# A change to a kernel

A Trainium2 kernel in raw Bass. Each change is traced through the code before it is run; then its result is given, and at the end why.

## The inputs

From the reference program:

~~~python
D_MODEL = 1024
BATCH = 1
SEQ = 1024
DEPTH = 2
DEC_BATCH = 8
DEC_SEQ = 1
PAST_LEN = 512
PAGE_SIZE = 128
N_A_LAYERS = DEPTH // 2
N_B_LAYERS = DEPTH - N_A_LAYERS
CHUNK = 128
CM_EXPAND = 2
CM_WIDTH = CM_EXPAND * D_MODEL
CM_GROUPS = 8
CM_GROUP_DIM = CM_WIDTH // CM_GROUPS
FA_HEAD_DIM = 64
FA_HEADS = D_MODEL // FA_HEAD_DIM
FA_WIDTH = FA_HEADS * FA_HEAD_DIM
Q_BLOCK = 128
DEEPNORM_ALPHA = (2.0 * DEPTH) ** 0.25
DEEPNORM_BETA = (8.0 * DEPTH) ** -0.25
FORGET_BIAS_INIT = 2.0
LN_EPS = 1e-5
kernel_name = 'hybrid_gmlp_fox_yoco_step'
~~~

The reference program's inputs, by name, type and shape:

~~~text
x_prompt: float32 [1, 1024, 1024]
x_sample: float32 [8, 1, 1024]
c_prompt: float32 [1, 1024]
c_sample: float32 [8, 1024]
cache_k: float32 [40, 128, 16, 64]
cache_v: float32 [40, 128, 16, 64]
cache_logf: float32 [40, 128, 16]
page_table: int32 [8, 4]
w_ada: float32 [2, 1024, 3072]
b_ada: float32 [2, 3072]
ln_g: float32 [2, 1024]
ln_b: float32 [2, 1024]
cm_w_in: float32 [1, 1024, 6144]
cm_b_in: float32 [1, 6144]
cm_ln_v_g: float32 [1, 2048]
cm_ln_v_b: float32 [1, 2048]
cm_w_s: float32 [1, 8, 128, 128]
cm_b_s: float32 [1, 8, 128]
cm_w_out: float32 [1, 2048, 1024]
cm_b_out: float32 [1, 1024]
kv_w: float32 [1024, 2064]
kv_b: float32 [2064]
fa_w_in: float32 [1, 1024, 2048]
fa_b_in: float32 [1, 2048]
fa_w_out: float32 [1, 1024, 1024]
fa_b_out: float32 [1, 1024]
~~~

## The kernel

This version passes the check below. Parts that the changes do not touch are left out, as marked.

~~~python
from contextlib import ExitStack
import concourse.bass as bass
from concourse import mybir
F32 = mybir.dt.float32
F32R = mybir.dt.float32r
BF16 = mybir.dt.bfloat16
I32 = mybir.dt.int32
ACT = mybir.ActivationFunctionType
ALU = mybir.AluOpType
AX = mybir.AxisListType
P = 128
D = 1024
KB = D // P
T = 1024
TT = T // P
NS = 8
TA = T + NS
TH = TA // 3
W = 2 * D
WB = W // P
H = 16
HD = 64
NP = 4
PAST = NP * P
HALF = 512
ALPHA = 4.0 ** 0.25
EPS = 1e-5
SCALE = HD ** -0.5
MASKED = -1e30
U_V, U_ZU, U_OUT, U_F, U_B, U_FA = 0, WB, 3 * WB, 4 * WB, 4 * WB + 1, 4 * WB + 1 + 4 * KB
U_FS = U_FA + KB
N_UNITS = U_FS
COLS = {}
# ... lines 34 to 38 left out
N_COLS = _n
def wait(eng, sem, value):
    if isinstance(value, int) and value <= 0:
        return
    eng.wait_ge(sem, value)
def settle(eng, sem):
    eng.sem_inc(sem, 1)
def trunk(nc, units, w_ada0, w_ada, c_t, x_t, cols_d, ws_t, bs_row, ln_rows, table, cache_k, cache_v, cache_f,
          y_out, ys_out, k_out, v_out, f_out, kqv_s_out, vn_out):
    ctx = ExitStack()
    with ctx:
        sems = {}
        def S(name):
            if name not in sems:
                sems[name] = ctx.enter_context(nc.semaphore(name))
            return sems[name]
        BASE = 16512
        R1 = BASE
        R2 = R1 + 2 * KB * TA * 4
        RW = R2 + WB * TA * 4
        R3 = RW + 6 * 4096
        RC = R3 + 45216
        def at(name, shape, dt, offset):
            return nc.alloc_sbuf_tensor_at(name, shape, dt, offset=offset)
        const_end = [RC]
        def const(name, shape, dt=F32):
            n = 1
            for s in shape[1:]:
                n *= s
            t = at(name, shape, dt, const_end[0])
            const_end[0] += (n * (2 if dt == BF16 else 4) + 31) // 32 * 32
            assert const_end[0] <= 229368
            return t
# ... lines 72 to 79 left out
        V = at("V", [P, WB, TT, P], F32, R2 + 512)
# ... lines 81 to 130 left out
        PZ = at("PZ", [P, NP, NS, P], F32, R1 + 32768)
# ... lines 132 to 153 left out
        mT = const("mT", [P, 48, 9])
        scT = const("scT", [P, KB, 9])
        one_p = const("one_p", [P, KB])
        xS = const("xS", [P, KB, NS])
# ... lines 158 to 161 left out
        rS = const("rS", [P, KB, NS])
        x1S = const("x1S", [P, KB, 9])
        hS = const("hS", [P, KB, 9])
# ... lines 165 to 195 left out
        def col(name, i=None):
            a, n = COLS[name]
            return cols[:, a:a + n] if i is None else cols[:, a + i:a + i + 1]
        def col_at(name, i):
            a, _ = COLS[name]
            return cols[:, bass.ds(a + i, 1)] if not isinstance(i, int) else col(name, i)
        def wide(ap, n):
            return ap.rearrange("p (a o) -> p a o", o=1).broadcast_to([ap.shape[0], ap.shape[1], n])
        def over(ap, n):
            return ap.rearrange("p (o b) -> p o b", o=1).broadcast_to([ap.shape[0], n, ap.shape[1]])
        ps = [ctx.enter_context(nc.psum_tensor(f"bank{i}{i + 1}", [P, 2, 512], F32)) for i in (0, 2, 4, 6)]
        def bank(b):
            return ps[b // 2][:, b % 2, :]
        SUMS = {1: 3, 2: 7, 3: 4}
        def pair(n):
            return ps[n][:, :, :].rearrange("p a b -> p (a b)")
        def third(s, t):
            return bank(3 * s + t)[:, 0:TH]
        def thirds(eng_op, s, sb, *rest):
            for t in range(3):
                last = eng_op(t, third(s, t), sb[:, t * TH:(t + 1) * TH], *rest)
            return last
        scr_x = nc.dram_tensor("scr_x", [KB, P, T], F32, kind="Internal").ap()
        scr_c = nc.dram_tensor("scr_c", [H, T], F32, kind="Internal").ap()
        scr_q = nc.dram_tensor("scr_q", [NS, D], F32, kind="Internal").ap()
        block = ctx.enter_context(nc.Block())
        @block.sync
        def _(sp):
# ... lines 224 to 232 left out
            sp.dma_start(ptab[:, :], table).then_inc(S("table_in"), 16)
            def load(u, slot, i=None):
                wait(sp, S("lo_ready"), u - 1)
                sp.dma_start(raw[:, slot, :, :], units[u, :, :, :]).then_inc(S(f"raw_in{slot}"), 16)
            load(0, 0)
            load(1, 1)
            with sp.Fori(0, WB // 2 - 1) as i:
                for s in range(2):
                    load(2 * i + 2 + s, s)
            for j in range(1):
                for s in range(2):
                    load(U_ZU + s, s)
                for s in range(2):
                    if s == 0:
                        sp.wait_ge(S("v_norm"), 1)
                    sp.dma_start(ada_ring[:, s, :, :], w_ada[s, :, :, :]).then_inc(S(f"ada_ring_in{s}"), 16)
            with sp.Fori(1, WB) as j:
                for s in range(2):
                    load(U_ZU + 2 * j + s, s)
                for s in range(2):
                    sp.wait_ge(S("ada_used"), 2 * j - 1 + s)
                    sp.dma_start(ada_ring[:, s, :, :], w_ada[2 * j + s, :, :, :])\
                      .then_inc(S(f"ada_ring_in{s}"), 16)
            for b in range(KB):
                for s in range(2):
                    load(U_OUT + 2 * b + s, s)
                if b == 0:
                    sp.wait_ge(S("y_split"), WB)
                if b >= 2:
                    sp.wait_ge(S("r_ready"), b - 1)
                sp.dma_start(xb[:, b % 2, :], x_t[:, b, 0:T]).then_inc(S(f"xb_in{b % 2}"), 16)
            load(U_F, 0)
            def load_b(m, s):
                wait(sp, S("mm"), 3 * m - 5)
                if isinstance(m, int) and m == 1:
                    sp.wait_ge(S("f_mm"), 1)
                settle(sp, S("settled"))
                load(U_B + m, s)
            for m in range(4):
                load_b(m, (m + 1) % 2)
# ... lines 273 to 275 left out
            for b in range(KB):
                if b == 0:
                    sp.wait_ge(S("mm"), 12 * KB - 5)
                if b == 1:
                    sp.wait_ge(S("mm"), 12 * KB - 2)
                load(U_FA + b, (U_FA + b) % 2)
                if b == 0:
                    sp.wait_ge(S("v_hl"), KB)
# ... lines 284 to 302 left out
            sp.wait_ge(S("ys_ready"), 1)
            sp.dma_start(ys_out, rS[:, :, :]).then_inc(S("ys_out"), 16)
            sp.wait_ge(S("ys_out"), 16)
        @block.gpsimd
# ... lines 307 to 330 left out
            def norm_v(j, s):
                wait(pool, S("spatial_done"), j - 1)
                pool.wait_ge(S("v_norm"), 1)
                g.tensor_tensor(vcur[:, s, :, :], V[:, j, :, :], wide(vr[:, :], P), ALU.mult).then_inc(S("vcur_mul"), 1)
                pool.wait_ge(S("vcur_mul"), j + 1)
                g.tensor_tensor(vcur[:, s, :, :], vcur[:, s, :, :], wide(vnm[:, :], P), ALU.add)\
                    .then_inc(S("vcur_ready"), 1)
# ... lines 338 to 354 left out
            def load_c(j, h):
                pool.dma_start(ckb[:, h, :], scr_c[bass.ds(2 * j + h, 1), :].broadcast_to([P, T])
                               if not isinstance(j, int) else scr_c[2 * j + h:2 * j + h + 1, :].broadcast_to([P, T]))\
                    .then_inc(S(f"ckb_in{h}"), 16)
            def store_kv(j, par):
                pool.wait_ge(S("evac"), 12 * j + 3)
                wait(pool, S("k_out"), 16 * j)
                g.tensor_tensor(kf[:, :], kq_hi[:, par, 0, :].bitcast(F32), kq_lo[:, par, 0, :].bitcast(F32), ALU.add)\
                    .then_inc(S("kf_ready"), 1)
                pool.wait_ge(S("kf_ready"), j + 1)
                pool.dma_start(k_out[j, :, :], kf[:, :]).then_inc(S("k_out"), 16)
                pool.wait_ge(S("evac"), 12 * j + 9)
                settle(pool, S("settled"))
                pool.dma_start(v_out[j, :, :], vT[:, :]).then_inc(S("v_out"), 16)
# ... lines 369 to 372 left out
            def phase(j, par):
                store_kv(j + 1, 1 - par)
                for h in range(2):
                    pool.wait_ge(S("nl_ready"), 16 * j + 15 + h)
                    load_c(j + 1, h)
# ... lines 378 to 385 left out
            def load_set(cache, b, s):
                for p in range(NP):
                    page = pool.value_load(ptab[0:1, bass.ds(b * NP + p, 1)], min_val=0, max_val=cache_k.shape[0] - 1)
                    pool.dma_start(pages[:, s, p, :], cache[bass.ds(page, 1), :, :].rearrange("a p c -> p (a c)"))\
                        .then_inc(S(f"pages_in{s}"), 16)
            def load_f(b):
                for p in range(NP):
                    page = pool.value_load(ptab[0:1, bass.ds(b * NP + p, 1)], min_val=0, max_val=cache_f.shape[0] - 1)
                    pool.dma_start(fpg[:, p, b, :], cache_f[bass.ds(page, 1), :, :].rearrange("a p h -> p (a h)"))\
                        .then_inc(S("fpg_in"), 16)
            def load_q(b, s):
                wait(pool, S("qk_prod"), NP * (b - 1))
                settle(pool, S("settled"))
                row = scr_q[b:b + 1, :] if isinstance(b, int) else scr_q[bass.ds(b, 1), :]
                pool.dma_start(qbs[s][:, :], row.broadcast_to([P, D])).then_inc(S(f"qb_in{s}"), 16)
# ... lines 401 to 430 left out
        def _(act):
            A = nc.scalar.activation
            def hi(u, slot, n, free="hl_used", value=None):
                act.wait_ge(S(f"raw_in{slot}"), 16 * n)
                wait(act, S(free), u - 1 if value is None else value)
                A(w_hi[:, slot, :, :], raw[:, slot, :, :], ACT.Copy).then_inc(S("hi_ready"), 1)
            def hi_scaled(u, slot, n, free, value):
                act.wait_ge(S(f"raw_in{slot}"), 16 * n)
                wait(act, S(free), value)
                for k in range(KB):
                    last = A(w_hi[:, slot, k, :], raw[:, slot, k, :], ACT.Copy, scale=one_p[:, k:k + 1])
                last.then_inc(S("hi_ready"), 1)
# ... lines 443 to 445 left out
            A(h_hi[:, :, T:TA], hsf[:, :, :], ACT.Copy).then_inc(S("hs_hi"), 1)
            hi(0, 0, 1)
            for k in range(KB):
                act.wait_ge(S("hf_ready"), k + 1)
                A(h_hi[:, k, 0:T], tmps[k % 2][:, 0:T], ACT.Copy).then_inc(S("h_hi_ready"), 1)
            def gelu_v(j, s):
                act.wait_ge(S("hl_used"), U_V + j + 1)
                wait(act, S("v_tr"), j - 1)
                wait(act, S("v_s"), j - 1)
                for t in range(3):
                    last = A(tmps[s][:, t * TH:(t + 1) * TH], third(s, t), ACT.Gelu_apprx_tanh,
                             bias=col_at("b_in", WB + j))
                last.then_inc(S("v_act"), 1)
            act.wait_ge(S("h_ready"), KB)
            for j in range(2):
                hi(j + 1, (j + 1) % 2, (j + 1) // 2 + 1)
                gelu_v(j, j % 2)
            with act.Fori(1, WB // 2) as i:
                for s in range(2):
                    hi(2 * i + s + 1, 1 - s, i + 1 + s)
                    gelu_v(2 * i + s, s)
            act.wait_ge(S("v_var"), 1)
            A(vr[:, :], vr[:, :], ACT.Sqrt).then_inc(S("v_sqrt"), 1)
            def sqrt_s(n):
                act.wait_ge(S("s_var"), n)
                A(rsd[:, :], rsd[:, :], ACT.Sqrt).then_inc(S("s_sqrt"), 1)
            sqrt_s(1)
            def act_zu(j):
                hi(U_ZU + 2 * j + 1, 1, WB // 2 + j + 1)
                act.wait_ge(S("hl_used"), U_ZU + 2 * j + 1)
                wait(act, S("y_ready"), j)
                for t in range(3):
                    last = A(tmp0[:, t * TH:(t + 1) * TH], third(0, t), ACT.Tanh, bias=hbz[:, bass.ds(j, 1)], scale=0.5)
                last.then_inc(S("z_th"), 1)
                hi(U_ZU + 2 * j + 2, 0, WB // 2 + j + 2)
                act.wait_ge(S("ada_used"), 2 * j + 2)
                for t in range(3):
                    last = A(tmp1[:, t * TH:(t + 1) * TH], third(1, t), ACT.Gelu_apprx_tanh, bias=col_at("b_in", j))
                last.then_inc(S("u_act"), 1)
            act.wait_ge(S("v_tr"), WB)
            act.wait_ge(S("v_s"), WB)
            act_zu(0)
            with act.Fori(1, WB) as j:
                act_zu(j)
            for k in range(WB):
                if k == 0:
                    act.wait_ge(S("y_ready"), WB)
                    act.wait_ge(S("ada_used"), 2 * WB)
                wait(act, S("y_lo_ready"), k - 1)
                A(y_tmp[:, k % 2, :], yT[:, k, :], ACT.Copy).then_inc(S("y_tmp_ready"), 1)
                if k == 2:
                    hi(U_OUT + 1, 1, U_OUT // 2 + 1)
            for b in range(KB):
                for s in range(2):
                    u = U_OUT + 2 * b + s + 1
                    if u > U_OUT + 1:
                        hi(u, u % 2, u // 2 + 1)
                if b == 0:
                    act.wait_ge(S("gate_ready"), 1)
                act.wait_ge(S("hl_used"), U_OUT + 2 * b + 2)
                wait(act, S("r_ready"), b)
                for t in range(3):
                    last = A(fg[:, t * TH:(t + 1) * TH], third(b % 2, t), ACT.Identity,
                             bias=gb[:, b:b + 1], scale=g1[:, b:b + 1])
                last.then_inc(S("fg_ready"), 1)
            def layer_norm_act(t, n0, dst, free):
                act.wait_ge(S("ln_var"), n0 + t + 1)
                A(lr[:, t % 2:t % 2 + 1], lr[:, t % 2:t % 2 + 1], ACT.Sqrt).then_inc(S("ln_sqrt"), 1)
                act.wait_ge(S("ln_stat"), n0 + t + 1)
                wait(act, S(free), t - 1)
                A(dst, pair(t % 2), ACT.Identity, bias=lnm[:, t % 2:t % 2 + 1], scale=lr[:, t % 2:t % 2 + 1])\
                    .then_inc(S("ln_hat"), 1)
            def x1_hi(t):
                act.wait_ge(S("x1f_ready"), t + 1)
                if t == 0:
                    act.wait_ge(S("hl_used"), U_OUT + 2 * KB)
                A(x_hi[:, :, t * P:(t + 1) * P], x1f[:, t % 2, :, :], ACT.Copy).then_inc(S("x1_hi"), 1)
            def split_hi(j, q):
                u = U_B + 4 * j + q
                n = 2 * j + (U_B + q) // 2 + 1
                free = ("hl_used", u - 1) if isinstance(j, int) and 4 * j + q < 2 else ("mm", 12 * j + 3 * q - 3)
                (hi_scaled if q in (1, 3) else hi)(u, (U_B + q) % 2, n, *free)
            split_hi(0, 0)
            sqrt_s(2)
            for t in range(TT):
                layer_norm_act(t, 0, xhat[:, t % 2, :, :].rearrange("p a b -> p (a b)"), "ln1_back")
                if t >= 1:
                    x1_hi(t - 1)
            x1_hi(TT - 1)
            act.wait_ge(S("f_abs"), 1)
            A(fe[:, :], fe[:, :], ACT.Exp, scale=-1.0).then_inc(S("f_exp"), 1)
            act.wait_ge(S("f_exp"), 1)
            A(fe[:, :], fe[:, :], ACT.Ln, bias=1.0).then_inc(S("f_ln"), 1)
            def evac_hi(j, q, half, par):
                act.wait_ge(S("mm"), 12 * j + 3 * q + half + 2)
                src = bank((q + half + 1) % 2)
# ... lines 542 to 556 left out
            def v_hi(j):
                act.wait_ge(S("vt_done"), j + 1)
                wait(act, S("pv_done"), 16 * j)
                A(Vhl[:, :, :, 0, :], pair(2).rearrange("p (t h d) -> p t h d", t=TT, h=2), ACT.Copy)\
                    .then_inc(S("v_hi"), 1)
            def pt_high(j, i):
                nk = i // 2 + 1
                act.wait_ge(S("t_done"), 16 * j + i + 1)
                wait(act, S("pv_done"), 16 * j + i)
                A(pt_hi[:, 0:nk, :], pair(2)[:, 0:nk * P], ACT.Copy).then_inc(S("pt_hi"), 1)
            def exp(j, i):
                nk = i // 2 + 1
                act.wait_ge(S("nl_ready"), 16 * j + i + 1)
                wait(act, S("rcp_ready"), 16 * j + max(i - 1, 0))
                A(prob[:, 0:nk * P], prob[:, 0:nk * P], ACT.Exp, bias=nmin[:, i % 2:i % 2 + 1], scale=-1.0,
                  accum_out=rsum[:, i % 2:i % 2 + 1]).then_inc(S("p_ready"), 1)
            def o_part(j, i):
                act.wait_ge(S("pv_done"), 16 * j + i + 1)
                act.wait_ge(S("rcp_ready"), 16 * j + i + 1)
                wait(act, S("o_evac"), 16 * j + i)
                A(otmp[:, :], bank(6 + i % 2)[:, HD:2 * HD], ACT.Copy, scale=rcp[:, i % 2:i % 2 + 1])\
                    .then_inc(S("otmp_ready"), 1)
# ... lines 579 to 585 left out
            HALVES = {2: (0, 0), 5: (0, 1), 7: (1, 0), 10: (1, 1), 13: (2, 0), 15: (2, 1)}
# ... lines 587 to 631 left out
        def _(dve):
            v = nc.vector
            chain = [0]
            def link(ins):
                chain[0] += 1
                ins.then_inc(S("dve_chain"), 1)
                dve.wait_ge(S("dve_chain"), chain[0])
            def lo(u, slot):
                dve.wait_ge(S("hi_ready"), u + 1)
                v.tensor_tensor(w_lo[:, slot, :, :], raw[:, slot, :, :], w_hi[:, slot, :, :].bitcast(F32), ALU.subtract)\
                    .then_inc(S("lo_ready"), 1)
            def lo_scaled(u, slot):
                dve.wait_ge(S("hi_ready"), u + 1)
                for k in range(KB):
                    last = v.scalar_tensor_tensor(w_lo[:, slot, k, :], raw[:, slot, k, :], one_p[:, k:k + 1],
                                                  w_hi[:, slot, k, :].bitcast(F32), ALU.mult, ALU.subtract)
                last.then_inc(S("lo_ready"), 1)
# ... lines 649 to 664 left out
            link(v.tensor_tensor(hsf[:, :, :], hsf[:, :, :], xT[:, :, T:TA], ALU.mult))
            v.tensor_tensor(hsf[:, :, :], hsf[:, :, :], mT[:, 0:8, 0:NS], ALU.add).then_inc(S("hs_ready"), 1)
            dve.wait_ge(S("hs_hi"), 1)
            v.tensor_tensor(h_lo[:, :, T:TA], hsf[:, :, :], h_hi[:, :, T:TA].bitcast(F32), ALU.subtract)
            lo(0, 0)
            def h_low(k):
                dve.wait_ge(S("h_hi_ready"), k + 1)
                v.tensor_tensor(h_lo[:, k, 0:T], tmps[k % 2][:, 0:T], h_hi[:, k, 0:T].bitcast(F32), ALU.subtract)\
                    .then_inc(S("h_ready"), 1)
# ... lines 674 to 688 left out
            def store_v(j, s):
                dve.wait_ge(S("v_act"), j + 1)
                v.tensor_copy(vS[:, j, :], tmps[s][:, T:TA]).then_inc(S("v_s"), 1)
                dve.wait_ge(S("v_tr"), j + 1)
                v.tensor_copy(V[:, j, :, :], pair(3).rearrange("p (t c) -> p t c", c=P)).then_inc(S("v_stored"), 1)
            def stats(jq):
                dve.wait_ge(S("v_stored"), 4 * jq + 4)
                for t in range(TT):
                    last = v.bn_stats(vstat[:, t, jq, :], V[:, 4 * jq:4 * jq + 4, t, :])
                return last
# ... lines 699 to 711 left out
            v.scalar_tensor_tensor(vnm[:, :], mv[:, :, 0], -1.0, vr[:, :], ALU.mult, ALU.mult).then_inc(S("v_norm"), 1)
            def sample_norm(n, x, nb, gname, g0, bname, out):
                link(v.tensor_reduce(red[:, :], x.rearrange("p b n -> p n b"), AX.X, ALU.add))
                v.tensor_scalar(red[:, :], red[:, :], 1.0 / (nb * P), None, ALU.mult).then_inc(S("s_sum"), 1)
                dve.wait_ge(S("s_mm"), 2 * n - 1)
                link(v.tensor_copy(mean[:, :], bank(SUMS[n])[:, 0:NS]))
                link(v.tensor_tensor(out, x, over(mean[:, :], nb), ALU.subtract))
                link(v.tensor_tensor(sq[:, 0:nb, :], out, out, ALU.mult))
                link(v.tensor_reduce(red[:, :], sq[:, 0:nb, :].rearrange("p b n -> p n b"), AX.X, ALU.add))
                v.tensor_scalar(red[:, :], red[:, :], 1.0 / (nb * P), None, ALU.mult).then_inc(S("s_sum"), 1)
                dve.wait_ge(S("s_mm"), 2 * n)
                v.tensor_scalar(rsd[:, :], bank(SUMS[n])[:, 0:NS], EPS, None, ALU.add).then_inc(S("s_var"), 1)
                dve.wait_ge(S("s_sqrt"), n)
                link(v.reciprocal(rsd[:, :], rsd[:, :]))
                link(v.tensor_tensor(out, out, over(rsd[:, :], nb), ALU.mult))
                a, b = COLS[gname][0] + g0, COLS[bname][0] + g0
                link(v.tensor_tensor(out, out, wide(cols[:, a:a + nb], NS), ALU.mult))
                return v.tensor_tensor(out, out, wide(cols[:, b:b + nb], NS), ALU.add)
            link(sample_norm(1, vS[:, :, :], WB, "v_g", 0, "v_b", vnS[:, :, :]))
            link(v.tensor_tensor(sgS[:, :, :], vnS[:, :, :], wide(col("w_s00"), NS), ALU.mult))
            v.tensor_tensor(sgS[:, :, :], sgS[:, :, :], wide(col("b_s0"), NS), ALU.add).then_inc(S("vn_s"), 1)
            def dve_zu(j):
                lo(U_ZU + 2 * j + 1, 1)
                dve.wait_ge(S("z_th"), j + 1)
                v.tensor_scalar(tmp0[:, :], tmp0[:, :], 1.0, None, ALU.add).then_inc(S("z_th1"), 1)
# ... lines 737 to 743 left out
                v.scalar_tensor_tensor(sgm[:, :, :], pair(3).rearrange("p (t c) -> p t c", c=P), col_at("v_g", j),
                                       Cst[:, bass.ds(j, 1), :].broadcast_to([P, TT, P]), ALU.mult, ALU.add)\
                    .then_inc(S("sgm_ready"), 1)
                lo(U_ZU + 2 * j + 2, 0)
                dve.wait_ge(S("u_act"), j + 1)
                dve.wait_ge(S("z_silu"), j + 1)
                v.tensor_tensor(tmp0[:, :], tmp0[:, :], tmp1[:, :], ALU.mult).then_inc(S("uz_ready"), 1)
                v.tensor_tensor(mT[:, bass.ds(16 + 2 * j, 2), :], bank(5)[:, 360:378].rearrange("p (a n) -> p a n", n=9),
                                cols[:, bass.ds(16 + 2 * j, 2)].rearrange("p (a o) -> p a o", o=1).broadcast_to([P, 2, 9]),
                                ALU.add).then_inc(S("ada_ev"), 1)
# ... lines 754 to 762 left out
                dve_zu(j)
            for k in range(WB):
                dve.wait_ge(S("y_tmp_ready"), k + 1)
                if k == 0:
                    dve.wait_ge(S("hl_used"), U_OUT)
                v.tensor_tensor(y_lo[:, k, :], yT[:, k, :], y_tmp[:, k % 2, :].bitcast(F32), ALU.subtract)\
                    .then_inc(S("y_lo_ready"), 1)
                dve.wait_ge(S("y_lo_ready"), k + 1)
                v.tensor_copy(y_hi[:, k, :], yT[:, k, :]).then_inc(S("y_split"), 1)
                if k == 2:
                    lo(U_OUT + 1, 1)
            def gates(layer, bname):
                a = 24 * layer + 16
                link(v.tensor_scalar(g1[:, :], mT[:, a:a + 8, 8], 1.0, None, ALU.add))
                v.tensor_scalar(gS[:, :, :], mT[:, a:a + 8, 0:NS], 1.0, None, ALU.add)
                link(v.tensor_tensor(gb[:, :], g1[:, :], col(bname), ALU.mult))
            dve.wait_ge(S("ada_ev"), WB)
            gates(0, "b_out")
            v.tensor_scalar(one_p[:, :], mT[:, 32:40, 8], 1.0, None, ALU.add).then_inc(S("gate_ready"), 1)
            for b in range(KB):
                for s in range(2):
                    u = U_OUT + 2 * b + s + 1
                    if u > U_OUT + 1:
                        lo(u, u % 2)
                dve.wait_ge(S("fg_ready"), b + 1)
                dve.wait_ge(S(f"xb_in{b % 2}"), 16 * (b // 2 + 1))
                v.tensor_scalar(rS[:, b, :], bank(3 * (b % 2) + 2)[:, TH - NS:TH], col("b_out", b), None, ALU.add)
                v.scalar_tensor_tensor(rT[:, b, :], xb[:, b % 2, :], ALPHA, fg[:, 0:T], ALU.mult, ALU.add)\
                    .then_inc(S("r_ready"), 1)
            dve.wait_ge(S("r_ready"), KB)
            def residual_s(x):
                link(v.tensor_tensor(rS[:, :, :], rS[:, :, :], gS[:, :, :], ALU.mult))
                link(v.scalar_tensor_tensor(rS[:, :, :], x, ALPHA, rS[:, :, :], ALU.mult, ALU.add))
            residual_s(xS[:, :, :])
            link(sample_norm(2, rS[:, :, :], KB, "ln_g", 0, "ln_b", x1S[:, :, 0:NS]))
            v.tensor_copy(x1S[:, :, 8], mT[:, 24:32, 8])
            v.tensor_copy(hS[:, :, 8], mT[:, 24:32, 8])
            link(v.tensor_scalar(hS[:, :, 0:NS], mT[:, 32:40, 0:NS], 1.0, None, ALU.add))
            link(v.tensor_tensor(hS[:, :, 0:NS], hS[:, :, 0:NS], x1S[:, :, 0:NS], ALU.mult))
            v.tensor_tensor(hS[:, :, 0:NS], hS[:, :, 0:NS], mT[:, 24:32, 0:NS], ALU.add).then_inc(S("s_in"), 1)
            def layer_norm_stats(t, n0):
                dve.wait_ge(S("ln_tr"), n0 + t + 1)
                for h in range(2):
                    last = v.bn_stats(lst[:, h, :], ps[t % 2][:, h, :])
                link(last)
                wait(dve, S("ln_hat"), n0 + t - 1)
                link(v.bn_aggr(lmv[:, t % 2, :], lst[:, :, :].rearrange("p a b -> p (a b)")))
                v.tensor_scalar(lr[:, t % 2:t % 2 + 1], lmv[:, t % 2, 1:2], EPS, None, ALU.add)\
                    .then_inc(S("ln_var"), 1)
                dve.wait_ge(S("ln_sqrt"), n0 + t + 1)
                link(v.reciprocal(lr[:, t % 2:t % 2 + 1], lr[:, t % 2:t % 2 + 1]))
                v.scalar_tensor_tensor(lnm[:, t % 2:t % 2 + 1], lmv[:, t % 2, 0:1], -1.0, lr[:, t % 2:t % 2 + 1],
                                       ALU.mult, ALU.mult).then_inc(S("ln_stat"), 1)
            def x1_back(t):
                dve.wait_ge(S("ln1_back"), t + 1)
                if t >= 2:
                    dve.wait_ge(S(f"scr_x_out{t % 2}"), 16 * (t // 2))
                    dve.wait_ge(S("x1_hi"), t - 1)
                    dve.wait_ge(S("x1_ready"), t - 1)
                for k in range(KB):
                    last = v.tensor_scalar(x1f[:, t % 2, k, :], pair(2 + t % 2)[:, k * P:(k + 1) * P],
                                           col("ln_g", k), col("ln_b", k), ALU.mult, ALU.add)
                last.then_inc(S("x1f_ready"), 1)
            def x1_lo(t):
                dve.wait_ge(S("x1_hi"), t + 1)
                v.tensor_tensor(x_lo[:, :, t * P:(t + 1) * P], x1f[:, t % 2, :, :],
                                x_hi[:, :, t * P:(t + 1) * P].bitcast(F32), ALU.subtract).then_inc(S("x1_ready"), 1)
            def split_lo(j, q):
                (lo_scaled if q in (1, 3) else lo)(U_B + 4 * j + q, (U_B + q) % 2)
            for t in range(TT):
                layer_norm_stats(t, 0)
                if t == 2:
                    split_lo(0, 0)
                if t >= 1:
                    x1_back(t - 1)
                if t >= 2:
                    x1_lo(t - 2)
            x1_back(TT - 1)
            x1_lo(TT - 2)
            x1_lo(TT - 1)
            dve.wait_ge(S("f_mm"), 1)
            for half in range(2):
                v.tensor_scalar(fp[:, half * HALF:(half + 1) * HALF], bank(half)[0:H, :], cols[0:H, COLS["b_f"][0]:COLS["b_f"][0] + 1],
                                None, ALU.add)
            v.tensor_scalar(fp[:, T:TA], bank(2)[0:H, 0:NS], cols[0:H, COLS["b_f"][0]:COLS["b_f"][0] + 1], None, ALU.add)\
# ... lines 848 to 859 left out
            def evac_s(j, q):
                dve.wait_ge(S("mm"), 12 * j + 3 * q + 1)
                v.tensor_scalar(kqvzS[:, q, j, :], bank(q % 2)[:, 0:9], col_at("b_kqvz", q * KB + j), None, ALU.add)\
                    .then_inc(S("evac"), 1)
                if q == 3:
                    dve.wait_ge(S("evac"), 12 * j + 3 * q + 1)
                    wait(dve, S("ev_hi"), 6 * j)
                    v.tensor_scalar(hbz2[:, :], kqvzS[:, 3, j, 8:9], 0.5, None, ALU.mult).then_inc(S("hbz_ready"), 1)
            EV = {0: 0, 1: 2, 3: 4}
            def evac_lo(j, q, half, par):
# ... lines 870 to 881 left out
                elif q == 1:
                    v.scalar_tensor_tensor(kq_lo[:, par, 1, cs], src, kqvzS[:, 1, j, 8:9],
                                           kq_hi[:, par, 1, cs].bitcast(F32), ALU.add, ALU.subtract).then_inc(S("evac"), 1)
                else:
                    wait(dve, S("zs_done"), 2 * j + half)
                    if isinstance(j, int) and j == 0:
                        for t in range(2):
                            dve.wait_ge(S(f"scr_x_out{t}"), 16 * TT // 2)
# ... lines 890 to 893 left out
            def v_lo(j):
                dve.wait_ge(S("v_hi"), j + 1)
                v.tensor_tensor(Vhl[:, :, :, 1, :], pair(2).rearrange("p (t h d) -> p t h d", t=TT, h=2),
                                Vhl[:, :, :, 0, :].bitcast(F32), ALU.subtract).then_inc(S("v_hl"), 1)
            def tok(n, dst, src):
                dve.wait_ge(S("tok_mm"), n)
                v.tensor_copy(dst[:, :], pair(src)[0:NS, :]).then_inc(S("tok_ready"), 1)
            def score(n):
                b, p = divmod(n, NP)
                if n == 0:
                    dve.wait_ge(S("k_out"), 16 * KB)
                if p == 0:
                    dve.wait_ge(S(f"pages_in{b % 2}"), 16 * NP * (b // 2 + 1))
                    dve.wait_ge(S(f"qb_in{b % 2}"), 16 * (b // 2 + 1))
                v.tensor_tensor(pages[:, b % 2, p, :], pages[:, b % 2, p, :], qbs[b % 2][:, :], ALU.mult)\
                    .then_inc(S("qk_prod"), 1)
                dve.wait_ge(S("qk_prod"), n + 1)
                last = v.tensor_reduce(scol[:, p, b, :], pages[:, b % 2, p, :].rearrange("p (h d) -> p h d", d=HD), AX.X, ALU.add)
                if p == NP - 1:
                    last.then_inc(S("pages_used"), 1)
            EARLY = 13
            def logits(j, i):
                nk = i // 2 + 1
                dve.wait_ge(S("s_done"), 16 * j + i + 1)
                if i < 2:
                    dve.wait_ge(S(f"ckb_in{i}"), 16 * j + 16)
                wait(dve, S("t_done"), 16 * j + i)
                settle(dve, S("settled"))
                v.tensor_tensor_reduce(out=prob[:, 0:nk * P], in0=pair(1)[:, 0:nk * P], in1=ckb[:, i % 2, 0:nk * P],
                                       scale=-SCALE, scalar=3e38, op0=ALU.add, op1=ALU.min,
                                       accum_out=nmin[:, i % 2:i % 2 + 1]).then_inc(S("nl_ready"), 1)
            def pt_low(j, i):
                nk = i // 2 + 1
                dve.wait_ge(S("pt_hi"), 16 * j + i + 1)
                v.tensor_tensor(pt_lo[:, 0:nk, :], pair(2)[:, 0:nk * P].rearrange("p (t c) -> p t c", c=P),
                                pt_hi[:, 0:nk, :].bitcast(F32), ALU.subtract).then_inc(S("pt_ready"), 1)
                dve.wait_ge(S("p_ready"), 16 * j + i + 1)
                wait(dve, S("otmp_ready"), 16 * j + max(i - 1, 0))
                v.reciprocal(rcp[:, i % 2:i % 2 + 1], rsum[:, i % 2:i % 2 + 1]).then_inc(S("rcp_ready"), 1)
            def o_full(j, i):
                dve.wait_ge(S("otmp_ready"), 16 * j + i + 1)
                if i == 0:
                    wait(dve, S("ot_done"), j)
                v.scalar_tensor_tensor(otok[:, i // 2, (i % 2) * HD:(i % 2 + 1) * HD], bank(6 + i % 2)[:, 0:HD],
                                       rcp[:, i % 2:i % 2 + 1], otmp[:, :], ALU.mult, ALU.add).then_inc(S("o_evac"), 1)
            def gate_o(j):
                dve.wait_ge(S("ot_done"), j + 1)
                dve.wait_ge(S("zs_done"), 2 * j + 2)
                v.tensor_tensor(y2T[:, j, :], pair(1), y2T[:, j, :], ALU.mult).then_inc(S("y2_ready"), 1)
# ... lines 943 to 948 left out
            HALVES = {2: (0, 0), 5: (0, 1), 7: (1, 0), 10: (1, 1), 13: (2, 0), 15: (2, 1)}
            def phase(j, par, more):
                for i in range(16):
                    if i >= 1:
                        pt_low(j, i - 1)
                    logits(j, i)
                    if more and i == 0:
                        evac_s(j + 1, 0)
                    if more and i in HALVES:
                        evac_lo(j + 1, *HALVES[i], 1 - par)
                    if more and i in (5, 10):
                        evac_s(j + 1, i // 5)
                    if more and i in (0, 5, 10):
                        split_lo(j + 1, i // 5 + 1)
                    if i >= 1:
                        o_full(j, i - 1)
                    if not more and i == 1:
                        tok(1, qtok1, 0)
                    if not more and i >= 16 - EARLY:
                        score(i - 16 + EARLY)
                pt_low(j, 15)
                o_full(j, 15)
# ... lines 971 to 985 left out
            for k in range(KB):
                dve.wait_ge(S("y2_hi"), k + 1)
                v.tensor_tensor(y2_lo[:, k, :], y2T[:, k, :], y2_hi[:, k, :].bitcast(F32), ALU.subtract)\
                    .then_inc(S("y2_split"), 1)
            taken = EARLY
            for b in range(KB):
                if b + 1 < KB:
                    lo(U_FA + b + 1, (U_FA + b + 1) % 2)
                for half in range(2):
                    n = 2 * b + half
                    dve.wait_ge(S("fg2_ready"), n + 1)
                    if half == 0:
                        dve.wait_ge(S(f"xb2_in{b % 2}"), 16 * (b // 2 + 1))
                    v.scalar_tensor_tensor(r2T[:, b, half * HALF:(half + 1) * HALF], xb2[:, b % 2, half * HALF:(half + 1) * HALF],
                                           ALPHA, fg2[:, half, :], ALU.mult, ALU.add).then_inc(S("r2_ready"), 1)
                    for m in range(1 + (n % 2 == 1 and n < 6)):
                        score(taken)
                        taken += 1
                    if n == 10:
                        tok(2, qtok, 2)
                        tok(3, ktok, 3)
                    if n == 12:
                        tok(4, vtok, 2)
            assert taken == NS * NP
            dve.wait_ge(S("tok_ready"), 4)
# ... lines 1011 to 1040 left out
            def finish(t):
                dve.wait_ge(S("ln_hat"), TT + t + 1)
                v.tensor_tensor(xh2[:, t % 2, :], xh2[:, t % 2, :], g_row[:, :], ALU.mult).then_inc(S("ln2_mul"), 1)
                dve.wait_ge(S("ln2_mul"), t + 1)
                if t >= 2:
                    dve.wait_ge(S(f"y_out{t % 2}"), 16 * (t // 2))
                v.tensor_tensor(yo[:, t % 2, :], xh2[:, t % 2, :], b_row[:, :], ALU.add).then_inc(S("yo_ready"), 1)
# ... lines 1048 to 1060 left out
            link(v.tensor_tensor(rS[:, :, :], bank(5)[:, 0:KB * NS].rearrange("p (a b) -> p a b", b=NS),
                                 wide(col("fa_b_out"), NS), ALU.add))
            residual_s(x1S[:, :, 0:NS])
            sample_norm(3, rS[:, :, :], KB, "ln_g", KB, "ln_b", rS[:, :, :]).then_inc(S("ys_ready"), 1)
        @block.tensor
        def _(pe):
            mm = nc.tensor.matmul
            def three(out, lhs_hi, lhs_lo, rhs_hi, rhs_lo, first, last):
                mm(out, lhs_lo, rhs_hi, start=first, stop=False)
                mm(out, lhs_hi, rhs_lo, start=False, stop=False)
                return mm(out, lhs_hi, rhs_hi, start=False, stop=last)
# ... lines 1072 to 1088 left out
            def block_a(u, slot, s, k0=0, rhs=(h_hi, h_lo), nk=KB, waits=None):
                pe.wait_ge(S("lo_ready"), u + 1)
                for k in range(KB):
                    if waits:
                        pe.wait_ge(S(waits), k0 + k + 1)
                    for t in range(3):
                        last = three(third(s, t), w_hi[:, slot, k, :], w_lo[:, slot, k, :],
                                     rhs[0][:, k0 + k, t * TH:(t + 1) * TH], rhs[1][:, k0 + k, t * TH:(t + 1) * TH],
                                     k0 + k == 0, k0 + k == nk - 1)
                return last
            def transpose_v(j, s):
                pe.wait_ge(S("v_act"), j + 1)
                wait(pe, S("v_stored"), j)
                for t in range(TT):
                    last = nc.tensor.transpose(pair(3)[:, t * P:(t + 1) * P], tmps[s][:, t * P:(t + 1) * P], ident[:, :])
                last.then_inc(S("v_tr"), 1)
            def block_v(j, s, waits=None):
                wait(pe, S("v_act"), j - 1)
                last = block_a(j, s, s, waits=waits)
                last.then_inc(S("hl_used"), 1)
# ... lines 1109 to 1112 left out
            with pe.Fori(1, WB // 2) as i:
                for s in range(2):
                    block_v(2 * i + s, s)
                    transpose_v(2 * i + s - 1, 1 - s)
            transpose_v(WB - 1, 1)
            def sample_sums(n):
                for i in range(2):
                    pe.wait_ge(S("s_sum"), 2 * n - 1 + i)
                    mm(bank(SUMS[n])[:, 0:NS], ones[:, :], red[:, :], start=True, stop=True).then_inc(S("s_mm"), 1)
            sample_sums(1)
            def block_zu(j, s):
                wait(pe, S("z_silu"), j) if not isinstance(j, int) or j else pe.wait_ge(S("v_act"), WB)
                last = block_a(U_ZU + 2 * j, 0, 0)
                last.then_inc(S("hl_used"), 1)
                pe.wait_ge(S("vcur_ready"), j + 1)
                wait(pe, S("sgm_ready"), j) if not isinstance(j, int) or j else pe.wait_ge(S("v_stored"), WB)
                g = j // 2 if isinstance(j, int) else None
                for t in range(TT):
                    rhs = wsT[:, g, :] if g is not None else wsT[:, bass.ds(block_zu.g, 1), :].rearrange("p a c -> p (a c)")
                    last = mm(pair(3)[:, t * P:(t + 1) * P], vcur[:, s, t, :], rhs, start=True, stop=True)
                last.then_inc(S("spatial_done"), 1)
                if not isinstance(j, int) or j:
                    wait(pe, S("u_act"), j)
                    wait(pe, S("ada_ev"), j)
                else:
                    pe.wait_ge(S("s_var"), 1)
                block_a(U_ZU + 2 * j + 1, 1, 1).then_inc(S("hl_used"), 1)
                for a in range(2):
                    pe.wait_ge(S(f"ada_ring_in{a}"), 16 * (j + 1))
                    for k in range(KB):
                        last = mm(bank(5)[:, 360 + 9 * a:369 + 9 * a], ada_ring[:, a, k, :], scT[:, k, :],
                                  start=(k == 0), stop=(k == KB - 1))
                    last.then_inc(S("ada_used"), 1)
# ... lines 1146 to 1151 left out
            def block_out(b, s, waits=None):
                if b < 2:
                    pe.wait_ge(S("z_silu" if b == 0 else "ada_ev"), WB)
                    if b == 1:
                        pe.wait_ge(S("u_act"), WB)
                else:
                    pe.wait_ge(S("r_ready"), b - 1)
                block_a(U_OUT + 2 * b, 0, s, 0, (y_hi, y_lo), WB, waits).then_inc(S("hl_used"), 1)
                last = block_a(U_OUT + 2 * b + 1, 1, s, KB, (y_hi, y_lo), WB, waits)
                last.then_inc(S("hl_used"), 1)
            for b in range(KB):
                block_out(b, b % 2, "y_split" if b == 0 else None)
            pe.wait_ge(S("r_ready"), KB)
            sample_sums(2)
            def ln_forward(t, src, n0):
                wait(pe, S("ln_hat"), n0 + t - 1)
                for k in range(KB):
                    last = nc.tensor.transpose(pair(t % 2)[:, k * P:(k + 1) * P], src[:, k, t * P:(t + 1) * P], ident[:, :])
                last.then_inc(S("ln_tr"), 1)
            def ln_backward(t):
                pe.wait_ge(S("ln_hat"), t + 1)
                wait(pe, S("x1f_ready"), t - 1)
                if t == 1:
                    pe.wait_ge(S("s_var"), 2)
                for k in range(KB):
                    last = nc.tensor.transpose(pair(2 + t % 2)[:, k * P:(k + 1) * P], xhat[:, t % 2, k, :], ident[:, :])
                last.then_inc(S("ln1_back"), 1)
            ln_forward(0, rT, 0)
            ln_forward(1, rT, 0)
            for t in range(TT):
                ln_backward(t)
                if t + 2 < TT:
                    ln_forward(t + 2, rT, 0)
            def sample_cols(out, slot, src):
                for k in range(KB):
                    last = mm(out, raw[:, slot, k, :], src[:, k, :], start=(k == 0), stop=(k == KB - 1))
                return last
            def token_step(out, slot, half, k):
                cs = slice(half * HALF, half * HALF + HALF)
                return three(out, w_hi[:, slot, k, :], w_lo[:, slot, k, :], x_hi[:, k, cs], x_lo[:, k, cs],
                             k == 0, k == KB - 1)
            pe.wait_ge(S("lo_ready"), U_F + 1)
            pe.wait_ge(S("s_in"), 1)
            pe.wait_ge(S("x1_ready"), TT)
            for half in range(2):
                for k in range(KB):
                    last = token_step(bank(half), 0, half, k)
            last.then_inc(S("hl_used"), 1)
            sample_cols(bank(2)[:, 0:9], 0, x1S).then_inc(S("f_mm"), 1)
            def step(j, q, n):
                slot = (U_B + q) % 2
                half, k = divmod(n, KB)
                if n == 0:
                    wait(pe, S("evac"), 12 * j + 3 * q - 1)
                    pe.wait_ge(S("lo_ready"), U_B + 4 * j + q + 1)
                    last = sample_cols(bank(q % 2)[:, 0:9], slot, hS if q in (1, 3) else x1S)
                    last.then_inc(S("mm"), 1)
                if k == 0:
                    wait(pe, S("evac"), 12 * j + 3 * q + half)
                last = token_step(bank((q + half + 1) % 2), slot, half, k)
                if k == KB - 1:
                    last.then_inc(S("mm"), 1)
            def transpose_vt(j):
                pe.wait_ge(S("evac"), 12 * j + 9)
                wait(pe, S("pt_ready"), 16 * j)
                for t in range(TT):
                    last = nc.tensor.transpose(pair(2)[:, t * P:(t + 1) * P], vT[:, t * P:(t + 1) * P], ident[:, :])
                last.then_inc(S("vt_done"), 1)
# ... lines 1220 to 1238 left out
            def turn(q, n):
                for c in range(KB):
                    last = mm(pair(n)[0:NS, c * P:(c + 1) * P], kqvzS[:, q, c, 0:NS], ident[:, :], start=True, stop=True)
                last.then_inc(S("tok_mm"), 1)
            def transpose_p(j, i):
                nk = i // 2 + 1
                pe.wait_ge(S("p_ready"), 16 * j + i + 1)
                wait(pe, S("pt_ready"), 16 * j + i)
                if i == 0:
                    pe.wait_ge(S("v_hl"), j + 1)
                for k in range(nk):
                    last = nc.tensor.transpose(pair(2)[:, k * P:(k + 1) * P], prob[:, k * P:(k + 1) * P], ident[:, :])
                last.then_inc(S("t_done"), 1)
            def values(j, i):
                nk = i // 2 + 1
                h = i % 2
                pe.wait_ge(S("pt_ready"), 16 * j + i + 1)
                wait(pe, S("o_evac"), 16 * j + max(i - 1, 0))
                out = bank(6 + h)
                for k in range(nk):
                    mm(out[:, 0:2 * HD], pt_hi[:, k, :], Vhl[:, k, h, :, :].rearrange("p a d -> p (a d)"),
                       start=(k == 0), stop=False)
                    last = mm(out[:, 0:HD], pt_lo[:, k, :], Vhl[:, k, h, 0, :], start=False, stop=(k == nk - 1))
                last.then_inc(S("pv_done"), 1)
# ... lines 1263 to 1281 left out
                def z_steps(a, b):
                    for n in range(a, b):
                        if more:
                            step(j + 1, 3, n)
# ... lines 1286 to 1346 left out
            for b in range(NS):
                s = b % 4
                pe.wait_ge(S(f"pages_in{s}"), 16 * NP * (b // 4 + (5 if s < 2 else 1)))
                for p in range(NP):
                    for h in range(2):
# ... lines 1352 to 1370 left out
def kernel(**inputs):
# ... lines 1372 to 1375 left out
    def blocks(w):
        k, n = w.shape
        return w.reshape(k // D, KB, P, n // P, P).transpose(3, 0, 2, 1, 4)
# ... lines 1379 to 1393 left out
    def feature(v):
        return np.ascontiguousarray(v).reshape(-1, P).T
# ... lines 1396 to 1425 left out
    args = [nc.dram_tensor(k, a.shape, mybir.dt.from_np(a.dtype), kind="ExternalInput").ap() for k, a in arrays.items()]
    args += [nc.dram_tensor(k, s, F32, kind="ExternalOutput").ap() for k, s in outs.items()]
    trunk(nc, *args)
    r = run(nc, [arrays], core_ids=[0]).results[0]
    def rows(a):
        return np.ascontiguousarray(a.transpose(2, 0, 1)).reshape(1, T, H, HD)
    def decode(a):
        return np.ascontiguousarray(a.transpose(2, 1, 0)).reshape(NS, 1, -1)
# ... lines 1434 to 1440 left out
~~~

## The check

Each version is built for the chip and then run in the instruction-level simulator with its race detector on. The run must end, and the outputs must be finite and agree with the reference within bounds. A version can fail by a data race, a semaphore race, a deadlock, NaN or inf, wrong values, a read of memory that it has not written, or a refusal by the build. The simulator fills memory that was never written with NaN and refuses most reads of bytes that still belong to an earlier tile.

## Change 1, to the kernel above

~~~diff
--- before.py
+++ after.py
@@ -493,12 +493,13 @@
                     act.wait_ge(S("ada_used"), 2 * WB)
                 wait(act, S("y_lo_ready"), k - 1)
                 A(y_tmp[:, k % 2, :], yT[:, k, :], ACT.Copy).then_inc(S("y_tmp_ready"), 1)
-                if k == 2:
-                    hi(U_OUT + 1, 1, U_OUT // 2 + 1)
+                if k in (2, 13):
+                    u = U_OUT + (1 if k == 2 else 2)
+                    hi(u, u % 2, u // 2 + 1)
             for b in range(KB):
                 for s in range(2):
                     u = U_OUT + 2 * b + s + 1
-                    if u > U_OUT + 1:
+                    if u > U_OUT + 2:
                         hi(u, u % 2, u // 2 + 1)
                 if b == 0:
                     act.wait_ge(S("gate_ready"), 1)
@@ -526,9 +527,10 @@
                 free = ("hl_used", u - 1) if isinstance(j, int) and 4 * j + q < 2 else ("mm", 12 * j + 3 * q - 3)
                 (hi_scaled if q in (1, 3) else hi)(u, (U_B + q) % 2, n, *free)
             split_hi(0, 0)
-            sqrt_s(2)
             for t in range(TT):
                 layer_norm_act(t, 0, xhat[:, t % 2, :, :].rearrange("p a b -> p (a b)"), "ln1_back")
+                if t == 1:
+                    sqrt_s(2)
                 if t >= 1:
                     x1_hi(t - 1)
             x1_hi(TT - 1)
@@ -769,8 +771,9 @@
                     .then_inc(S("y_lo_ready"), 1)
                 dve.wait_ge(S("y_lo_ready"), k + 1)
                 v.tensor_copy(y_hi[:, k, :], yT[:, k, :]).then_inc(S("y_split"), 1)
-                if k == 2:
-                    lo(U_OUT + 1, 1)
+                if k in (2, 13):
+                    u = U_OUT + (1 if k == 2 else 2)
+                    lo(u, u % 2)
             def gates(layer, bname):
                 a = 24 * layer + 16
                 link(v.tensor_scalar(g1[:, :], mT[:, a:a + 8, 8], 1.0, None, ALU.add))
@@ -782,7 +785,7 @@
             for b in range(KB):
                 for s in range(2):
                     u = U_OUT + 2 * b + s + 1
-                    if u > U_OUT + 1:
+                    if u > U_OUT + 2:
                         lo(u, u % 2)
                 dve.wait_ge(S("fg_ready"), b + 1)
                 dve.wait_ge(S(f"xb_in{b % 2}"), 16 * (b // 2 + 1))
@@ -793,13 +796,6 @@
             def residual_s(x):
                 link(v.tensor_tensor(rS[:, :, :], rS[:, :, :], gS[:, :, :], ALU.mult))
                 link(v.scalar_tensor_tensor(rS[:, :, :], x, ALPHA, rS[:, :, :], ALU.mult, ALU.add))
-            residual_s(xS[:, :, :])
-            link(sample_norm(2, rS[:, :, :], KB, "ln_g", 0, "ln_b", x1S[:, :, 0:NS]))
-            v.tensor_copy(x1S[:, :, 8], mT[:, 24:32, 8])
-            v.tensor_copy(hS[:, :, 8], mT[:, 24:32, 8])
-            link(v.tensor_scalar(hS[:, :, 0:NS], mT[:, 32:40, 0:NS], 1.0, None, ALU.add))
-            link(v.tensor_tensor(hS[:, :, 0:NS], hS[:, :, 0:NS], x1S[:, :, 0:NS], ALU.mult))
-            v.tensor_tensor(hS[:, :, 0:NS], hS[:, :, 0:NS], mT[:, 24:32, 0:NS], ALU.add).then_inc(S("s_in"), 1)
             def layer_norm_stats(t, n0):
                 dve.wait_ge(S("ln_tr"), n0 + t + 1)
                 for h in range(2):
@@ -829,12 +825,22 @@
                                 x_hi[:, :, t * P:(t + 1) * P].bitcast(F32), ALU.subtract).then_inc(S("x1_ready"), 1)
             def split_lo(j, q):
                 (lo_scaled if q in (1, 3) else lo)(U_B + 4 * j + q, (U_B + q) % 2)
+            def decode_in():
+                residual_s(xS[:, :, :])
+                link(sample_norm(2, rS[:, :, :], KB, "ln_g", 0, "ln_b", x1S[:, :, 0:NS]))
+                v.tensor_copy(x1S[:, :, 8], mT[:, 24:32, 8])
+                v.tensor_copy(hS[:, :, 8], mT[:, 24:32, 8])
+                link(v.tensor_scalar(hS[:, :, 0:NS], mT[:, 32:40, 0:NS], 1.0, None, ALU.add))
+                link(v.tensor_tensor(hS[:, :, 0:NS], hS[:, :, 0:NS], x1S[:, :, 0:NS], ALU.mult))
+                v.tensor_tensor(hS[:, :, 0:NS], hS[:, :, 0:NS], mT[:, 24:32, 0:NS], ALU.add).then_inc(S("s_in"), 1)
             for t in range(TT):
                 layer_norm_stats(t, 0)
                 if t == 2:
                     split_lo(0, 0)
                 if t >= 1:
                     x1_back(t - 1)
+                if t == 1:
+                    decode_in()
                 if t >= 2:
                     x1_lo(t - 2)
             x1_back(TT - 1)
@@ -911,7 +917,7 @@
                 last = v.tensor_reduce(scol[:, p, b, :], pages[:, b % 2, p, :].rearrange("p (h d) -> p h d", d=HD), AX.X, ALU.add)
                 if p == NP - 1:
                     last.then_inc(S("pages_used"), 1)
-            EARLY = 13
+            EARLY = 10
             def logits(j, i):
                 nk = i // 2 + 1
                 dve.wait_ge(S("s_done"), 16 * j + i + 1)
@@ -998,7 +1004,7 @@
                         dve.wait_ge(S(f"xb2_in{b % 2}"), 16 * (b // 2 + 1))
                     v.scalar_tensor_tensor(r2T[:, b, half * HALF:(half + 1) * HALF], xb2[:, b % 2, half * HALF:(half + 1) * HALF],
                                            ALPHA, fg2[:, half, :], ALU.mult, ALU.add).then_inc(S("r2_ready"), 1)
-                    for m in range(1 + (n % 2 == 1 and n < 6)):
+                    for m in range(1 + (n % 2 == 1 and n < 12)):
                         score(taken)
                         taken += 1
                     if n == 10:
@@ -1119,11 +1125,12 @@
                 for i in range(2):
                     pe.wait_ge(S("s_sum"), 2 * n - 1 + i)
                     mm(bank(SUMS[n])[:, 0:NS], ones[:, :], red[:, :], start=True, stop=True).then_inc(S("s_mm"), 1)
-            sample_sums(1)
             def block_zu(j, s):
                 wait(pe, S("z_silu"), j) if not isinstance(j, int) or j else pe.wait_ge(S("v_act"), WB)
                 last = block_a(U_ZU + 2 * j, 0, 0)
                 last.then_inc(S("hl_used"), 1)
+                if isinstance(j, int) and j == 0:
+                    sample_sums(1)
                 pe.wait_ge(S("vcur_ready"), j + 1)
                 wait(pe, S("sgm_ready"), j) if not isinstance(j, int) or j else pe.wait_ge(S("v_stored"), WB)
                 g = j // 2 if isinstance(j, int) else None
@@ -1162,7 +1169,6 @@
             for b in range(KB):
                 block_out(b, b % 2, "y_split" if b == 0 else None)
             pe.wait_ge(S("r_ready"), KB)
-            sample_sums(2)
             def ln_forward(t, src, n0):
                 wait(pe, S("ln_hat"), n0 + t - 1)
                 for k in range(KB):
@@ -1180,6 +1186,8 @@
             ln_forward(1, rT, 0)
             for t in range(TT):
                 ln_backward(t)
+                if t == 0:
+                    sample_sums(2)
                 if t + 2 < TT:
                     ln_forward(t + 2, rT, 0)
             def sample_cols(out, slot, src):
@@ -1191,12 +1199,12 @@
                 return three(out, w_hi[:, slot, k, :], w_lo[:, slot, k, :], x_hi[:, k, cs], x_lo[:, k, cs],
                              k == 0, k == KB - 1)
             pe.wait_ge(S("lo_ready"), U_F + 1)
-            pe.wait_ge(S("s_in"), 1)
-            pe.wait_ge(S("x1_ready"), TT)
             for half in range(2):
+                pe.wait_ge(S("x1_ready"), TT // 2 * (half + 1))
                 for k in range(KB):
                     last = token_step(bank(half), 0, half, k)
             last.then_inc(S("hl_used"), 1)
+            pe.wait_ge(S("s_in"), 1)
             sample_cols(bank(2)[:, 0:9], 0, x1S).then_inc(S("f_mm"), 1)
             def step(j, q, n):
                 slot = (U_B + q) % 2
~~~

### Trace

1. Hunks in order.
 - ACT y-loop: `hi` for unit U_OUT+2 (slot 0) is now issued at k = 13. It touches `raw`, `w_hi`, `raw_in0`, `hl_used` and `hi_ready`.
 - ACT out-loop: the guard moves to `u > U_OUT + 2`.
 - ACT layer norm: `sqrt_s(2)` moves to t == 1, after `layer_norm_act(1)`.
 - DVE y-loop and out-loop: the matching `lo(U_OUT+2, 0)` at k = 13, with the same guard.
 - DVE: the decode block becomes `decode_in()`, called at t == 1. It touches `rS`, `x1S`, `hS`, `red`, bank 7, `s_sum` and `s_in`.
 - DVE: `EARLY` goes from 13 to 10, and the extra-score condition from n < 6 to n < 12.
 - PE: `sample_sums(1)` (bank 3) moves inside `block_zu(0)`, and `sample_sums(2)` (bank 7) moves after `ln_backward(0)`.
 - PE: the forget-gate matmuls wait for `x1_ready` per half, and the `s_in` wait moves before `sample_cols`.

2. Numbers for the first hunk: WB = 16, so U_ZU = 16 and U_OUT = 3 * WB = 48. At k = 2 the call is hi(49, 1, 25), as before. At k = 13 it is u = 50 and hi(50, 0, 26). The order of `hi_ready` stays 49, 50, 51, because the out-loop now starts at u = 51. The DVE's `lo` sequence is the same, so those counts match.

3. First wait of `hi(50, 0, 26)`: `act.wait_ge(S(f"raw_in{slot}"), 16 * n)`, which is raw_in0 >= 416. Which load brings slot 0 to 26 completions? The sync queue loads even units into slot 0: unit 0; then 2..14 in the first Fori (i = 0..6); then 16..46 for the z/u units; then 48 and 50. Units 0 to 48 are 25 loads (400), and unit 50 is the 26th. So this wait needs `load(50, 0)`.

4. Second wait: `hl_used >= u - 1 = 49`, meaning unit 48's matmuls are done. In `block_out(0, 0, "y_split")` unit 48 runs k = 0..7 with waits y_split >= 1..8. By k = 13 on ACT the DVE can have raised y_split that far, so this wait is satisfiable. Unit 49 needs y_split 9..16, but that is not required here.

5. When is `load(50, 0)` issued? The sync loop over b reads: for b = 0, load(48, 0) and load(49, 1); then `if b == 0: sp.wait_ge(S("y_split"), WB)`; then the `xb` DMA; and only with b = 1 does it reach load(50, 0). The wait is y_split >= 16, on the same sync instruction stream. A sequencer does not go past an unsatisfied wait, so load(50) is issued only once y_split has reached 16. Its own `lo_ready` wait (u - 1 = 49) is met by then and plays no part.

6. Can y_split reach 16 while ACT is at k = 13? The DVE raises y_split once per k, after `dve.wait_ge(S("y_tmp_ready"), k + 1)`. ACT issues the `y_tmp` copy for k = 13 (y_tmp_ready = 14) and then calls hi(50, 0, 26). The copies for k = 14 and 15 are behind it in ACT's stream. The DVE completes k = 13, giving y_split = 14, then enters lo(50, 0), which waits hi_ready >= 51, signalled only by that same `hi`. So y_split stops at 14.

7. The cycle: ACT waits for raw_in0 = 416; load(50) stands behind the sync queue's y_split >= 16; y_split 15 and 16 need ACT's k = 14 and 15 copies, which stand behind the wait. Does the k == 2 call have the same fault? No: hi(49, 1, 25) needs load(49), which precedes the y_split wait. In the earlier version hi(50) came after all sixteen copies, where y_split could reach 16. Only the new placement closes the loop, and every schedule meets it. PE stalls too, since unit 49 at k = 6 waits y_split >= 15.

8. Does anything go wrong before that point? `sample_sums(1)` is the only earlier change. Its bank 3 is free of block U_ZU, which runs in `third(0, t)`, banks 0..2. The reader of bank 3 as `third(1, 0)`, the last gelu, is covered by `v_act >= WB` at the head of `block_zu(0)`. The later write of banks 3..5 still follows `pe.wait_ge(S("s_var"), 1)`. The second `mm` waits for the second s_sum, which follows the DVE's copy of `mean`.

9. Could that move itself hang? `block_a(16, ...)` needs lo_ready >= 17. ACT's last gelu trip (i = 7, s = 1) issues hi(16). No `lo(16)` stands in the printed lines between `sample_norm(1, ...)` and `dve_zu`, whose first call is lo(17); `lo(16)` therefore falls earlier, in the left-out lines, since `lo_ready` counts in unit order. ACT's `sqrt_s(1)` waits s_var, which depends on PE's first block and then the sums, with no return edge to ACT. It closes.

10. Later hunks, briefly. With `decode_in()` at t = 1, the DVE has done stats 1 and `x1_back(0)`. PE, after `ln_backward(0)`, waits s_sum 3 and then writes bank 7; `ln_backward(1)`, which writes banks 6 and 7, waits s_var 2. ACT's `sqrt_s(2)` comes after `layer_norm_act(1)`, whose ln_stat 2 precedes `decode_in`. No cycle there.

11. The split x1_ready waits: half 0 reads columns 0..511, tokens t = 0..3, covered by x1_ready >= 4. Banks 0 and 1 were last read for t = 6, and `ln_backward(7)` has already waited ln_hat >= 8. `s_in` still precedes the use of `x1S`.

12. Scores: 10 early (i = 6..15), then 16 plus one extra at n = 1, 3, 5, 7, 9, 11, which is 22; the total is 32 = NS * NP, so the assert holds.

13. Weighing: the later moves are ordered by printed waits and are never reached. The hi(50) call in the y-loop waits for a load that cannot be issued until the y-loop has finished. The forecast is a hang: ACT at raw_in0 >= 416, DVE at hi_ready >= 51, the sync queue at y_split >= 16.

Verdict before the run: it deadlocks (chance of passing: 2 in 100).

### Result

The version deadlocked.

~~~text
DeadlockException: Deadlock detected!
simulate(): machine quiescent with 49 timeline(s) still parked — deadlock:
  core 0 I-1937: parked on SemWait { wait: SyncWait { sync_type: semaphore, id: 110, ant_name: Some("raw_in0"), wait_mode: sem_ge_imm, wait_value: Some(416), wait_reg: None }, receive_overhead_ns: 4 }
  core 0 I-272: parked on SemWait { wait: SyncWait { sync_type: semaphore, id: 116, ant_name: Some("y_split"), wait_mode: sem_ge_imm, wait_value: Some(16), wait_reg: None }, receive_overhead_ns: 0 }
  core 0 I-3665: parked on SemWait { wait: SyncWait { sync_type: semaphore, id: 176, ant_name: Some("hi_ready"), wait_mode: sem_ge_imm, wait_value: Some(51), wait_reg: None }, receive_overhead_ns: 7 }
  core 0 I-556: parked on SemWait { wait: SyncWait { sync_type: semaphore, id: 147, ant_name: Some("x1f_ready"), wait_mode: sem_ge_imm, wait_value: Some(1), wait_reg: None }, receive_overhead_ns: 8 }
[cut]
~~~

## Trying a fix

Step 7 found this cycle: I-1937 is ACT's `raw_in0` wait at 416, I-272 the sync queue's `y_split` wait at 16, I-3665 the DVE's `hi_ready` wait at 51. The repair issues `load(50, 0)` before that `y_split` wait, which guards only the `xb` DMA.

~~~diff
--- before.py
+++ after.py
@@ -256,6 +256,9 @@
             for b in range(KB):
                 for s in range(2):
-                    load(U_OUT + 2 * b + s, s)
+                    u = U_OUT + 2 * b + s
+                    if u != U_OUT + 2:
+                        load(u, s)
                 if b == 0:
+                    load(U_OUT + 2, 0)
                     sp.wait_ge(S("y_split"), WB)
                 if b >= 2:
~~~

`load(50, 0)` keeps its `lo_ready` wait at 49, which `lo(48)` meets before the y-loop, so `raw_in0` reaches 416 without `y_split` at 16. Unit 50 is skipped at b = 1, so slot 0 keeps one load per unit. `hl_used` at 49 needs only `y_split` 8. The remaining risk is in hunks not yet reached, `decode_in()` and the moved scores, whose buffers and page loads lie partly in left-out lines. Chance of passing: 83 in 100.

The patched version passed the check.

The run confirms that the cycle is gone and that the rest of change 1 passes with it; it was not run on a chip. The patch cures the fault, adds no wait and gives up no part of the change. No run tested the later hunks alone. That the `y_split` wait "guards only the `xb` DMA" was a guess, since the line placing `xb` is left out.

## Why change 1 failed

The deciding rule is that an engine's stream stops at an unmet wait, as the parked waits show, so a load is issued only once every wait ahead of it has been met. Before the change, the out-loop position of `hi` for unit 50, behind all sixteen copies, protected these lines. A chip would hang too; the Trainium skill's page on hangs lists an unsatisfiable set of semaphore waits as a usual cause (not run).

The trace in hindsight. The forecast before the run was right, and steps 3 to 7 decided it. Step 9 placed `lo(16)` in left-out lines by inference from the `lo_ready` order. Steps 10 to 12 cleared instructions that the failing run never reached; only the assert of step 12 had been evaluated, when the kernel was built. The patched version's pass supports those steps and step 9 in the simulator, since its only difference is where unit 50 is loaded; on a chip they were not run.

To carry over. When a consumer is moved earlier on one engine, find the load it waits for in the issuing queue and check every wait ahead of that load: none may depend on work that now stands behind the moved consumer.
